# A change to a kernel

A Trainium2 kernel in raw Bass. Each change is traced through the code before it is run; then its result is given, and at the end why.

## The inputs

From the reference program:

~~~python
D_MODEL = 1024
BATCH = 1
SEQ = 1024
DEPTH = 1
DEC_BATCH = 1
DEC_SEQ = 64
PAST_LEN = 2048
CHUNK = 64
Q_BLOCK = 128
MIX_WIDTH = D_MODEL
DIFF_WIDTH = MIX_WIDTH // 2
SB_WIDTH = MIX_WIDTH - DIFF_WIDTH
DIFF_HEADS = 4
DIFF_QK_DIM = 64
DIFF_V_DIM = DIFF_WIDTH // DIFF_HEADS
DIFF_QK_WIDTH = DIFF_HEADS * 2 * DIFF_QK_DIM
SB_HEADS = 8
SB_HEAD_DIM = SB_WIDTH // SB_HEADS
IN_WIDTH = 2 * DIFF_QK_WIDTH + DIFF_WIDTH + 3 * SB_WIDTH
D_FF = -(-8 * D_MODEL // (3 * 256)) * 256
RMS_EPS = 1e-6
NEG_INF = -1e30
kernel_name = 'hymba_diff_stickbreak_stream_step'
_drawn_inputs = setup_inputs
def setup_inputs(seed: int = 0) -> dict:
    key = jax.random.key(seed)
    ks = jax.random.split(key, 20)
    f32 = jnp.float32
    nrm = lambda k, shape, scale: jax.random.normal(k, shape, f32) * scale
    return {
        'x_prompt': nrm(ks[0], (BATCH, SEQ, D_MODEL), 1.0),
        'x_sample': nrm(ks[1], (DEC_BATCH, DEC_SEQ, D_MODEL), 1.0),
        'cache_diff_k': nrm(ks[2], (DEPTH, DEC_BATCH, PAST_LEN, DIFF_HEADS, 2 * DIFF_QK_DIM), 1.0),
        'cache_diff_v': nrm(ks[3], (DEPTH, DEC_BATCH, PAST_LEN, DIFF_HEADS, DIFF_V_DIM), 1.0),
        'cache_sb_k': nrm(ks[4], (DEPTH, DEC_BATCH, PAST_LEN, SB_HEADS, SB_HEAD_DIM), 1.0),
        'cache_sb_v': nrm(ks[5], (DEPTH, DEC_BATCH, PAST_LEN, SB_HEADS, SB_HEAD_DIM), 1.0),
        'norm_attn_g': 1.0 + nrm(ks[6], (DEPTH, D_MODEL), 0.02),
        'w_in': nrm(ks[7], (DEPTH, D_MODEL, IN_WIDTH), D_MODEL ** -0.5),
        'lambda_q1': nrm(ks[8], (DEPTH, DIFF_QK_DIM), 0.1),
        'lambda_k1': nrm(ks[9], (DEPTH, DIFF_QK_DIM), 0.1),
        'lambda_q2': nrm(ks[10], (DEPTH, DIFF_QK_DIM), 0.1),
        'lambda_k2': nrm(ks[11], (DEPTH, DIFF_QK_DIM), 0.1),
        'diff_subln_g': 1.0 + nrm(ks[12], (DEPTH, DIFF_V_DIM), 0.02),
        'w_out': nrm(ks[13], (DEPTH, MIX_WIDTH, D_MODEL), MIX_WIDTH ** -0.5),
        'norm_ffn_g': 1.0 + nrm(ks[14], (DEPTH, D_MODEL), 0.02),
        'w_gate': nrm(ks[15], (DEPTH, D_MODEL, D_FF), D_MODEL ** -0.5),
        'w_up': nrm(ks[16], (DEPTH, D_MODEL, D_FF), D_MODEL ** -0.5),
        'w_down': nrm(ks[17], (DEPTH, D_FF, D_MODEL), D_FF ** -0.5),
        'norm_final_g': 1.0 + nrm(ks[18], (D_MODEL,), 0.02),
    }
def setup_inputs(seed=0):
    import zlib
    import numpy as np
    out = dict(_drawn_inputs(seed))
    spreads = {}
    factors = {'norm_attn_g': 2.734,
     'lambda_k1': 8.0,
     'lambda_q2': 8.0,
     'diff_subln_g': 6.046,
     'norm_ffn_g': 4.566,
     'norm_final_g': 8.402,
     'cache_diff_k': 8.0,
     'cache_diff_v': 8.0}
    for name, (base, spread) in spreads.items():
        noise = np.random.default_rng([zlib.crc32(name.encode()), seed]).standard_normal(out[name].shape)
        drawn = base * np.exp(spread * noise) if base else spread * noise
        out[name] = __import__('jax').numpy.asarray(drawn.astype(out[name].dtype))
    for name, factor in factors.items():
        out[name] = (out[name] * factor).astype(out[name].dtype)
    return out
~~~

## The kernel

This version passes the check below. Parts that the changes do not touch are left out, as marked.

~~~python
import itertools
import math
from contextlib import ExitStack
import concourse.bass as bass
from concourse import mybir
F32 = mybir.dt.float32
F32R = mybir.dt.float32r
ALU = mybir.AluOpType
ACT = mybir.ActivationFunctionType
AX = mybir.AxisListType
P = 128
CHUNK = 64
# ... lines 13 to 15 left out
BANK = 512
# ... lines 17 to 25 left out
def rstd_pool(nc, pool, ms, sumsq, rstd, neg_half, width, done, count):
    nc.gpsimd.tensor_scalar(ms, sumsq, 1.0 / width, EPS, ALU.mult, ALU.add).then_inc(done, 1)
    pool.wait_ge(done, 2 * count + 1)
    nc.gpsimd.tensor_tensor(rstd, ms, neg_half, ALU.pow).then_inc(done, 1)
def project(nc, t):
    tiles = token_tiles(t["seq"], t["dec"])
    dec = t["dec"]
    NT, T = len(tiles), t["seq"] + dec
    D = t["x_prompt"].shape[1]
    KD = D // P
    NG = t["w_in"].shape[1] // BANK
    w_in = t["w_in"].rearrange("(k p) n -> p k n", p=P)
    with ExitStack() as ctx:
        def sbuf(name, shape, dtype=F32):
            return ctx.enter_context(nc.sbuf_tensor(name, shape, dtype))
        def psum(name, shape):
            return ctx.enter_context(nc.psum_tensor(name, shape, F32))
        def sem(name):
            return ctx.enter_context(nc.semaphore(name))
        x_sb = sbuf("x_sb", [P, 3, D])
        xn = sbuf("xn", [P, 2, D])
        squares = sbuf("squares", [P, D])
        g_sb = sbuf("g_sb", [P, D])
# ... lines 49 to 51 left out
        nT_hi = sbuf("nT_hi", [P, KD, T + dec], F32R)
        nT_lo = sbuf("nT_lo", [P, KD, T], F32R)
        w_raw = sbuf("w_raw", [P, 2, KD, BANK])
        w_hi, w_lo = ([t["shared"][:, (2 * b + a) * KD * BANK:(2 * b + a + 1) * KD * BANK]
                       .rearrange("p (k n) -> p k n", k=KD) for b in range(2)] for a in range(2))
        out_sb = t["staging"][:, 0:4 * BANK].rearrange("p (s n) -> p s n", n=BANK)
# ... lines 58 to 77 left out
        early = g_sb[:, 0:6 * CHUNK].rearrange("p (j n) -> p j n", n=CHUNK)
# ... lines 79 to 83 left out
        def _(sp):
# ... lines 85 to 89 left out
            for i in range(NT):
# ... lines 91 to 95 left out
                if i == 0:
                    sp.dma_start(g_sb[:], t["norm_attn_g"].partition_broadcast(P)).then_inc(g_loaded, 16)
# ... lines 98 to 109 left out
            for slot, kind in zip(t["raw_order"], "qk"):
                sp.dma_start(t["staging"][:, slot * BANK:(slot + 1) * BANK].rearrange("p (i n) -> p i n", n=P),
# ... lines 112 to 114 left out
        def _(pool):
            def split_w(g):
                for k in range(0, KD, 1 if g else 2):
# ... lines 118 to 120 left out
                    nc.gpsimd.tensor_tensor(w_lo[g % 2][:, k], w_raw[:, g % 2, k],
                                            w_hi[g % 2][:, k].bitcast(F32), ALU.subtract).then_inc(w_lo_done, 1)
# ... lines 123 to 132 left out
        def _(act):
            def square(i):
                n = tiles[i][1]
                act.wait_ge(x_loaded[i % 3], 16 * (i // 3 + 1))
                norm_rows_act(nc, act, x_sb[0:n, i % 3], squares[0:n], sumsq[0:n, i:i + 1], squared, i)
# ... lines 138 to 145 left out
            def evacuate(m):
# ... lines 147 to 150 left out
                nc.scalar.copy(out_sb[0:n, m % 4], ps_proj[0:n, m % 4]).then_inc(evacuated, 1)
# ... lines 152 to 154 left out
            for i in range(NT):
# ... lines 156 to 158 left out
                for j in range(2):
                    q = 2 * i + j
                    act.wait_ge(turned, q + 1)
                    nc.scalar.copy(nT_hi[:, 4 * j:4 * j + 4, t0:t0 + n], ps_turn[:, q % 4, :, 0:n]).then_inc(n_hi, 1)
# ... lines 163 to 170 left out
        def _(dve):
            def split_w(g):
# ... lines 173 to 175 left out
                for k in range(KD):
                    nc.vector.tensor_copy(w_hi[g % 2][:, k], w_raw[:, g % 2, k]).then_inc(w_hi_done, 1)
            def norm(i):
# ... lines 179 to 184 left out
                nc.vector.scalar_tensor_tensor(xn[0:n, i % 2], x_sb[0:n, i % 3], rstd[0:n, i:i + 1], g_sb[0:n],
                                               ALU.mult, ALU.mult).then_inc(normed, 1)
            def split_n(i):
                t0, n = tiles[i]
                for j in range(2):
                    q = 2 * i + j
                    dve.wait_ge(n_hi, q + 1)
                    dst = nT_hi[:, 4 * j:4 * j + 4, T:T + n] if i == NT - 1 else nT_lo[:, 4 * j:4 * j + 4, t0:t0 + n]
                    nc.vector.tensor_tensor(dst, ps_turn[:, q % 4, :, 0:n],
                                            nT_hi[:, 4 * j:4 * j + 4, t0:t0 + n].bitcast(F32),
                                            ALU.subtract).then_inc(n_lo, 1)
            def sum_sample(g):
                m = g * NT + NT - 1
                dve.wait_ge(evacuated, m + 1)
                nc.vector.tensor_tensor(out_sb[0:dec, m % 4], ps_proj[dec:2 * dec, m % 4], out_sb[0:dec, m % 4],
                                        ALU.add).then_inc(summed, 1)
            norm(0)
            for half in range(2):
                dve.wait_ge(w_first_loaded[half], 16)
                for k in range(half * KD // 2, (half + 1) * KD // 2):
                    nc.vector.tensor_copy(w_hi[0][:, k], w_raw[:, 0, k]).then_inc(w_hi_done, 1)
                    if k % 2:
                        dve.wait_ge(w_hi_done, k + 1)
                        nc.vector.tensor_tensor(w_lo[0][:, k], w_raw[:, 0, k], w_hi[0][:, k].bitcast(F32),
                                                ALU.subtract).then_inc(w_lo_first, 1)
# ... lines 210 to 221 left out
            for j in range(2):
                nc.vector.tensor_tensor_reduce(lam_prod[:, j], lambdas[:, 2 * j], lambdas[:, 2 * j + 1],
                                               1.0, 0.0, ALU.mult, ALU.add, t["lam"][:, j:j + 1]).then_inc(t["lam_dve"], 1)
        @block.tensor
        def _(pe):
# ... lines 227 to 238 left out
            def multiply_sample(g):
                m = g * NT + NT - 1
                wide, narrow = ps_proj[:, m % 4], ps_proj[0:dec, m % 4]
                for k in range(KD):
                    both = nT_hi[:, k, T - dec:T + dec]
                    b_hi, b_lo = w_hi[g % 2][:, k], w_lo[g % 2][:, k]
# ... lines 245 to 252 left out
            for g in range(NG):
                for i in range(NT):
# ... lines 255 to 267 left out
                    for k in range(KD):
# ... lines 269 to 273 left out
                        b_hi, b_lo = w_hi[g % 2][:, k], w_lo[g % 2][:, k]
# ... lines 275 to 282 left out
    t0, n = token_tiles(t["seq"], t["dec"])[i]
# ... lines 284 to 290 left out
def attend(nc, t):
    seq, dec, past = t["seq"], t["dec"], t["past"]
    NU, ND, SPU = 8, 4, 5
    NSTEP, SB0 = NU * SPU, ND * SPU
# ... lines 295 to 303 left out
    RAW, RING, ZS, AT, LAG, POS = 6, 4, 4, 4, 2, 5
# ... lines 305 to 325 left out
    def blocks(x):
# ... lines 327 to 331 left out
    def groups(x):
        sizes = (4, 4, 3, 3, 3) if is_sample(x) else (3, 3, 3) if is_diff(x) else (4, 4, 4, 4, 2)
        ends = list(itertools.accumulate(sizes))
        return [blocks(x)[b - a:b] for a, b in zip(sizes, ends)]
# ... lines 336 to 350 left out
    for u in range(NU):
# ... lines 352 to 359 left out
    KD = t["w_out"].shape[0] // P
# ... lines 361 to 400 left out
    with ExitStack() as ctx:
        def sbuf(name, shape, dtype=F32):
            return ctx.enter_context(nc.sbuf_tensor(name, shape, dtype))
        def psum(name, shape):
            return ctx.enter_context(nc.psum_tensor(name, shape, F32))
        def sem(name):
            return ctx.enter_context(nc.semaphore(name))
# ... lines 408 to 420 left out
        raw = t["staging"][:].rearrange("p (s i n) -> p s i n", s=RAW, n=P)
# ... lines 422 to 472 left out
        def _(sp):
# ... lines 474 to 562 left out
            for i in iterations:
# ... lines 564 to 566 left out
                if i % SPU == 1 and 0 <= (i + 4) // SPU < NU:
# ... lines 568 to 570 left out
                if i == NSTEP - 1:
                    sp.wait_ge(wo_lo_done, 2 * KD)
                    sp.wait_ge(prep_turned, PREPS * NU)
                    sp.wait_ge(shifted, VPIECES * (NU - ND))
# ... lines 575 to 580 left out
        def _(pool):
# ... lines 582 to 603 left out
            def split_w_out(n):
# ... lines 605 to 607 left out
                nc.gpsimd.tensor_tensor(t["wo_lo"][part], raw[:, slot_of(raw_of["wout", n])].rearrange("p a b -> p (a b)"),
                                        t["wo_hi"][part].bitcast(F32), ALU.subtract).then_inc(wo_lo_done, 1)
# ... lines 610 to 613 left out
        def _(act):
            nc.scalar.preload_act_table_set("natural_log_exp_and_others")
            def prepare(piece):
# ... lines 617 to 622 left out
                if what == "k":
                    nc.scalar.copy(kT_hi[u % 2][:, place:place + PP], src).then_inc(prep_hi, 1)
# ... lines 625 to 627 left out
                else:
# ... lines 629 to 631 left out
                    nc.scalar.copy(kT_hi[u % 2][:, place:place + dec], src[:, P:P + dec]).then_inc(prep_hi, 1)
# ... lines 633 to 656 left out
            def collect(x, g):
# ... lines 658 to 662 left out
                last = nc.scalar.copy(aT[:, G % AT, 0:f], ps_aT[:, G % 2, 0:f])
                if f < len(bl):
                    m = bl[f][4]
                    last = nc.scalar.copy(aT[0:m, G % AT, f], ps_aT[0:m, G % 2, f])
# ... lines 667 to 709 left out
        def _(dve):
            def prepare(piece):
# ... lines 712 to 715 left out
                if what == "k":
                    nc.vector.tensor_tensor(kT_lo[u % 2][:, place:place + PP], src,
                                            kT_hi[u % 2][:, place:place + PP].bitcast(F32),
                                            ALU.subtract).then_inc(prep_lo, 1)
                elif what == "q":
                    nc.vector.scalar_tensor_tensor(qT_lo[u % 2][:, place:place + PP], src, QSCALE,
                                                   qT_hi[u % 2][:, place:place + PP].bitcast(F32), ALU.mult,
                                                   ALU.subtract).then_inc(prep_lo, 1)
                else:
                    for a in HALVES:
                        part = (slice(a, a + CHUNK), slice(a, a + CHUNK))
                        nc.vector.scalar_tensor_tensor(qS_lo[u % 2][part], src[a:a + CHUNK, 0:dec], QSCALE,
                                                       qS_hi[u % 2][part].bitcast(F32), ALU.mult, ALU.subtract)
                    nc.vector.tensor_tensor(kT_lo[u % 2][:, place:place + dec], src[:, P:P + dec],
                                            kT_hi[u % 2][:, place:place + dec].bitcast(F32),
                                            ALU.subtract).then_inc(prep_lo, 1)
# ... lines 732 to 749 left out
            def read_scores(x, j):
# ... lines 751 to 763 left out
                for h in range(banks(x)):
# ... lines 765 to 775 left out
                    nc.vector.tensor_tensor_reduce(z(x, h * HALF + off + a, m), ps_z[:, (e + h) % RING, 0:m], table,
                                                   1.0, start, ALU.add, ALU.min,
# ... lines 778 to 780 left out
            def combine(x, r):
# ... lines 782 to 799 left out
                nc.vector.scalar_tensor_tensor(z(x, off, n), z(x, HALF + off, n), ratio[:, x % 4, r:r + 1],
                                               z(x, off, n), ALU.mult, ALU.add).then_inc(ready, 1)
# ... lines 802 to 815 left out
            def shift(piece):
# ... lines 817 to 822 left out
                if rows >= P:
                    cur = v[u % 2][:, place:place + rows // P]
                    nc.vector.tensor_tensor(cur, raw[:, slot_of(e)], cur, ALU.subtract).then_inc(shifted, 1)
                else:
                    cur = v[u % 2][0:rows, place]
                    nc.vector.tensor_tensor(cur, raw[0:rows, slot_of(e), 0], cur, ALU.subtract).then_inc(shifted, 1)
            def split_w_out(n):
                k, j = divmod(n, 2)
                e = raw_of["wout", n]
                if n == 0:
                    dve.wait_ge(scored, seg0[SPU * (NU - 1)])
# ... lines 834 to 836 left out
            def negative_lambda():
                dve.wait_ge(lam_act, 1)
                nc.vector.tensor_tensor(lam[:, 4:5], lam[:, 3:4], lam[:, 2:3], ALU.subtract).then_inc(lam_dve, 1)
                dve.wait_ge(lam_dve, 3)
                nc.vector.tensor_scalar(lam[:, 5:6], lam[:, 4:5], -LAM_INIT, None, ALU.add).then_inc(lam_dve, 1)
# ... lines 842 to 884 left out
        def _(pe):
# ... lines 886 to 898 left out
            def prepare(piece):
# ... lines 900 to 902 left out
                bank = bank_of["prep", piece]
                pe.wait_ge(raw_loaded[slot_of(e)], raw_landed[e])
                release(bank)
                ps = ps_z[:, bank % RING]
# ... lines 907 to 958 left out
            def values(G):
# ... lines 960 to 974 left out
                for i, (r, k, h, _, m) in enumerate(groups(x)[g]):
                    w = aT[0:m, G % AT, i]
                    n = parts(x)[r][2]
                    first, final = k == 0, (k + 1) * P >= n
                    val = v[u % 2][0:m, (NB if is_sample(x) else 0) + k]
                    out = ps_o[:, x % 2]
                    if is_diff(x):
                        last = nc.tensor.matmul(out[:, r * P:(r + 1) * P], w, val, start=first, stop=final)
                    elif is_sample(x):
                        for a in HALVES:
                            last = nc.tensor.matmul(out[a:a + CHUNK, 0:dec], val[:, a:a + CHUNK], w[:, a:a + CHUNK],
                                                    start=first, stop=final)
                    else:
                        a = h * CHUNK
                        last = nc.tensor.matmul(out[a:a + CHUNK, r * P:(r + 1) * P], val[:, a:a + CHUNK], w,
                                                start=first, stop=final)
# ... lines 991 to 1010 left out
def mix(nc, t):
    tiles = token_tiles(t["seq"], t["dec"])
    NT = len(tiles)
    D = t["x_prompt"].shape[1]
    KD = D // P
    DW = t["mixed1"].shape[1]
    NH = DW // P
    HK = KD // 2
    wo_hi, wo_lo = t["wo_hi"], t["wo_lo"]
    lam = t["lam"]
    with ExitStack() as ctx:
        def sbuf(name, shape, dtype=F32):
            return ctx.enter_context(nc.sbuf_tensor(name, shape, dtype))
        def psum(name, shape):
            return ctx.enter_context(nc.psum_tensor(name, shape, F32))
        def sem(name):
            return ctx.enter_context(nc.semaphore(name))
# ... lines 1028 to 1036 left out
        g_sb = sbuf("g3", [P, D])
# ... lines 1038 to 1063 left out
        n_out = sem("n_out")
        h_stored = t["h_stored"]
        n_hi, n_lo, sums = t["n_hi"], t["n_lo"], t["sums"]
        raw_n, part_hi, part_lo = t["raw_n"], t["part_hi"], t["part_lo"]
        TH, near = t["half"], t["seq"] - t["half"]
        block = ctx.enter_context(nc.Block())
        @block.sync
        def _(sp):
            def load_h(j):
                m = tiles[j][1]
                if j >= 3:
                    sp.wait_ge(h_stored[j % 3], 16 * (j // 3))
                    sp.wait_ge(normed, j - 2)
                sp.dma_start(h_ring[0:m, j % 3], split_rows(tiles, t["x_prompt"], t["x_sample"], j)) \
                    .then_inc(h_loaded[j], 16)
            sp.dma_start(subln[:], t["diff_subln_g"].partition_broadcast(P)).then_inc(subln_loaded, 16)
            sp.dma_start(g_sb[:], t["norm_ffn_g"].partition_broadcast(P)).then_inc(g_loaded, 16)
            for s in range(4):
                sp.wait_ge(t["o_stored"][s], 32 * len(range(s, 40, 4)))
            for i in range(3):
                load_h(i)
            for i in range(2, NT):
# ... lines 1086 to 1093 stand in the diff
        @block.gpsimd
        def _(pool):
            def head_norm(i):
                n = tiles[i][1]
                pool.wait_ge(combined, 5 * i + 2)
                rstd_pool(nc, pool, head_ms[0:n, i], head_sq[0:n, i], head_rstd[0:n, i],
                          t["neg_half"][0:n, 0:NH], P, head_rstd_done, i)
            def row_norm(i):
                n = tiles[i][1]
                pool.wait_ge(squared, i + 1)
                rstd_pool(nc, pool, ms[0:n, i:i + 1], sumsq[0:n, i:i + 1], rstd[0:n, i:i + 1],
                          t["neg_half"][0:n, 0:1], D, rstd_done, i)
            head_norm(0)
            head_norm(1)
            for i in range(NT + 1):
                if i >= 1:
                    row_norm(i - 1)
                if i + 2 < NT:
                    head_norm(i + 2)
                if i in (6, 7):
                    k = i - 6
                    pool.wait_ge(n_hi, k + 1)
                    nc.gpsimd.tensor_tensor(part_lo[k], raw_n[k][0], part_hi[k].bitcast(F32),
                                            ALU.subtract).then_inc(n_lo, 1)
        @block.scalar
        def _(act):
            def split_m(i):
# ... lines 1121 to 1124 left out
                nc.scalar.copy(mT_hi[:, i % 2, HK:, 0:n], ms_raw[:, i % 2, :, 0:n]).then_inc(m_hi, 1)
                act.wait_ge(turned, i + 1)
                nc.scalar.copy(mT_hi[:, i % 2, 0:HK, 0:n], ps_m[:, i % 2, :, 0:n]).then_inc(m_hi, 1)
            split_m(0)
            for i in range(NT + 1):
                if i + 1 < NT:
                    split_m(i + 1)
                if i >= 1:
# ... lines 1133 to 1139 left out
                    for j in range(2):
                        act.wait_ge(n_turned, 2 * (i - 1) + j + 1)
                        for h, col, a, m in halves_of(t0, n, TH):
                            last = nc.scalar.copy(raw_n[j][h][:, :, col:col + m], ps_n[:, j, :, a:a + m])
                        last.then_inc(n_out, 1)
                    if i == 6:
                        act.wait_ge(n_out, 10)
                        for k in range(2):
                            nc.scalar.copy(part_hi[k], raw_n[k][0]).then_inc(n_hi, 1)
        @block.vector
        def _(dve):
            def combine(i):
# ... lines 1152 to 1154 left out
                squares = squares_m[0:n]
                dve.wait_ge(m_loaded[i % 2], m_landed(i))
                if i == NT - 1:
                    nc.vector.tensor_tensor(d, m1[0:n], d, ALU.add).then_inc(lam_combined, 1)
# ... lines 1159 to 1161 left out
                nc.vector.tensor_tensor(squares, d, d, ALU.mult).then_inc(combined, 1)
                dve.wait_ge(combined, 5 * i + 1)
                nc.vector.tensor_reduce(head_sq[0:n, i], squares.rearrange("p (h v) -> p h v", h=NH),
                                        AX.X, ALU.add).then_inc(combined, 1)
# ... lines 1166 to 1176 left out
            def split_m(i):
# ... lines 1178 to 1180 left out
                nc.vector.tensor_tensor(lo[:, HK:], ms_raw[:, i % 2, :, 0:n],
                                        mT_hi[:, i % 2, HK:, 0:n].bitcast(F32), ALU.subtract).then_inc(m_lo, 1)
                dve.wait_ge(m_hi, 2 * i + 2)
                nc.vector.tensor_tensor(lo[:, 0:HK], ps_m[:, i % 2, :, 0:n],
                                        mT_hi[:, i % 2, 0:HK, 0:n].bitcast(F32), ALU.subtract).then_inc(m_lo, 1)
            def add(i):
                n = tiles[i][1]
                for j in range(2):
# ... lines 1189 to 1191 left out
                    if i == NT - 1:
                        nc.vector.tensor_tensor(hh, ps_h[n:2 * n, m % 4], hh, ALU.add).then_inc(lows_added, 1)
                        dve.wait_ge(lows_added, j + 1)
                    nc.vector.tensor_tensor(hh, ps_h[0:n, m % 4], hh, ALU.add).then_inc(h_added, 1)
            def norm(i):
                n = tiles[i][1]
                dve.wait_ge(rstd_done, 2 * (i + 1))
                nc.vector.scalar_tensor_tensor(xn[0:n], h_ring[0:n, i % 3], rstd[0:n, i:i + 1], g_sb[0:n],
                                               ALU.mult, ALU.mult).then_inc(normed, 1)
            def first_sums():
# ... lines 1202 to 1204 left out
                nc.vector.tensor_tensor(b11, b12, b11, ALU.subtract).then_inc(sums, 1)
            def second_sums():
                dve.wait_ge(sums, 1)
                nc.vector.tensor_tensor(t["spare"][:, :, 0:near], raw_n[1][1][:, :, 0:near], raw_n[0][0][:, :, 0:near],
                                        ALU.subtract).then_inc(sums, 1)
# ... lines 1210 to 1212 left out
            for i in range(NT + 1):
                if i == NT:
                    first_sums()
                if i >= 1:
                    dve.wait_ge(h_loaded[i - 1], 16)
                    add(i - 1)
# ... lines 1219 to 1229 left out
        def _(pe):
            def turn_m(i):
# ... lines 1232 to 1235 left out
                for k in range(HK):
# ... lines 1237 to 1285 left out
def feed(nc, t):
    seq, dec = t["seq"], t["dec"]
    tiles = token_tiles(seq, dec)
    NT, T = len(tiles), seq + dec
    D = t["x_prompt"].shape[1]
    KD = D // P
    HK = KD // 2
    TH = t["half"]
    near = seq - TH
    CW = TH // 2
    WIDTH = HK * TH
    NF = t["w_gate"].shape[1] // P
    NU = NF
    NPROD = 7
    M = NPROD * NU
    RING = 6
    G = NF // 2
    NY = 2 * NT
    AREAS = 7
    with ExitStack() as ctx:
        def sbuf(name, shape, dtype=F32):
            return ctx.enter_context(nc.sbuf_tensor(name, shape, dtype))
        def psum(name, shape):
            return ctx.enter_context(nc.psum_tensor(name, shape, F32))
        def sem(name):
            return ctx.enter_context(nc.semaphore(name))
        staging, shared, blocks, raw_n, spare = t["staging"], t["shared"], t["blocks"], t["raw_n"], t["spare"]
        part_late = sbuf("part_late", [P, 2 * WIDTH], F32R)
        areas = t["areas"] + [part_late[:]]
        part_hi, part_lo = ([x[:, s * WIDTH:(s + 1) * WIDTH].rearrange("p (k n) -> p k n", k=HK) for x in areas]
                            for s in range(2))
        IN_SHARED = (shared.shape[1] - 6 * WIDTH) // (2 * HK * P)
        ring_more = sbuf("ring_more", [P, (RING - IN_SHARED) * 2 * HK * P], F32R)
        def ring_slot(s):
            x, s = (shared[:, 6 * WIDTH:], s) if s < IN_SHARED else (ring_more, s - IN_SHARED)
# ... lines 1321 to 1328 stand in the diff
        gate = blocks[:, 3 * WIDTH:3 * WIDTH + 4 * TH].rearrange("p (b n) -> p b n", n=TH)
        hidden = blocks[:, 4 * WIDTH:4 * WIDTH + 4 * TH].rearrange("p (b n) -> p b n", n=TH)
        ps = psum("ps_up", [P, 4, 2, BANK])
        ps_y = ps[:].rearrange("p a b n -> p (a b) n")
        def bank(u, s):
            return ps[:, (NPROD * u + s) % 4, :, 0:CW]
# ... lines 1335 to 1343 stand in the diff
            return x[:, hi:hi + T + dec], x[:, lo:lo + T - dec], x[:, w_hi:w_hi + D], x[:, w_lo:w_lo + D]
        sumsq = sbuf("sumsq4", [P, NT])
        ms = sbuf("ms4", [P, NT])
        rstd = sbuf("rstd4", [P, NT])
        n_hi, n_lo, sums = t["n_hi"], t["n_lo"], t["sums"]
        pair_loaded = t["pair_loaded"]
        w_sums = sem("w_sums")
        w_hi_done = sem("w_hi_done4")
        w_lo_done = sem("w_lo_done4")
        multiplied = sem("multiplied4")
        first_done = sem("first_done")
        gate_done = sem("gate_done")
        c11_done = sem("c11_done")
        p165_done = sem("p165_done")
        p16_done = sem("p16_done")
        p167_done = sem("p167_done")
        c22_done = sem("c22_done")
        c21_done = sem("c21_done")
# ... lines 1362 to 1369 stand in the diff
        wd_lo_done = sem("wd_lo_done")
        h_loaded = [sem(f"h_back{i}") for i in range(NT)]
        g_loaded = sem("g_loaded4")
        y_done = sem("y_done")
        y_added = sem("y_added")
        lows_added = sem("lows_added4")
        squared = sem("squared4")
        rstd_done = sem("rstd_done4")
        y_normed = sem("y_normed")
        y_stored = sem("y_stored")
        block = ctx.enter_context(nc.Block())
        def raw_parts(u):
            x = pair_raw[u % 2]
            return x[:, 0:HK, 0:P], x[:, HK:, 0:P], x[:, 0:HK, P:], x[:, HK:, P:]
        def product_source(m):
            u, s = divmod(m, NPROD)
            a11, a12, a21, a22 = raw_parts(u)
            return ((a11, 0), (a12, 0), (s2, 2), (s1, 1), (a21, 3), (a22, 0), (s4, 4))[s]
        def done(u, s):
            return NPROD * u + s + 1
        @block.sync
        def _(sp):
            def load(u):
                if u == 1:
                    sp.wait_ge(n_lo, 3)
                    sp.wait_ge(sums, 6)
                elif u >= 2:
                    sp.wait_ge(w_lo_done, NPROD * (u - 2) + 6)
                    sp.wait_ge(w_sums, 4 * (u - 1))
                load_pair(t, sp, u, pair_raw[u % 2])
            def store_hidden(p):
                sp.wait_ge(hidden_done, p + 1)
                dst = t["hT_dram"].rearrange("(f p) n -> p f n", p=P)[:, 2 * p:2 * p + 2]
                sp.dma_start(dst, hidden.rearrange("p (f b) n -> p f (b n)", f=2)).then_inc(hidden_stored, 16)
# ... lines 1404 to 1417 stand in the diff
                    sp.wait_ge(n_lo, AREAS)
                if i == 4:
                    sp.wait_ge(w_lo_done, M)
                if i == 6:
                    sp.wait_ge(hidden_done, NU // 2)
                if i == 8:
                    sp.wait_ge(hidden_stored, 16 * (NU // 2))
                sp.wait_ge(t["h_stored"][i % 3], 16 * (i // 3 + 1))
                sp.dma_start(h_all[0:n, i], t["h_dram"][t0:t0 + n, :]).then_inc(h_loaded[i], 16)
            load(1)
            for p in range(NU // 2):
                for u in (2 * p + 2, 2 * p + 3):
                    if u < NU:
                        load(u)
                if p == NU // 2 - 1:
                    for i in range(4):
                        load_h(i)
                    load_f(0)
# ... lines 1436 to 1448 stand in the diff
                sp.dma_start(split_rows(tiles, t["y_prompt"], t["y_sample"], i), h_all[0:n, i]) \
                    .then_inc(y_stored, 16)
            sp.wait_ge(y_stored, 16 * NT)
        @block.gpsimd
        def _(pool):
            for m in range(M):
                pool.wait_ge(w_hi_done, m + 1)
                w_hi, w_lo = ring[m % RING]
                nc.gpsimd.tensor_tensor(w_lo, product_source(m)[0], w_hi.bitcast(F32),
                                        ALU.subtract).then_inc(w_lo_done, 1)
# ... lines 1459 to 1470 stand in the diff
                rstd_pool(nc, pool, ms[0:n, i:i + 1], sumsq[0:n, i:i + 1], rstd[0:n, i:i + 1],
                          t["neg_half"][0:n, 0:1], D, rstd_done, i)
        @block.scalar
        def _(act):
            def split_w(m):
                u, s = divmod(m, NPROD)
                src, needs = product_source(m)
                act.wait_ge(pair_loaded[u % 2], 16 * (u // 2 + 1))
                if needs:
                    act.wait_ge(w_sums, 4 * u + needs)
                if m == IN_SHARED:
                    for i in range(3):
                        act.wait_ge(t["h_stored"][i], 16 * len(range(i, NT, 3)))
                if m >= RING:
                    act.wait_ge(multiplied, m - RING + 1)
                nc.scalar.copy(ring[m % RING][0], src).then_inc(w_hi_done, 1)
            def split_n(k):
                src = (spare, raw_n[0][0], raw_n[0][1], raw_n[1][0], raw_n[1][1])[k - 2]
                if k < 6:
                    act.wait_ge(sums, (4, 3, 5, 6)[k - 2])
                nc.scalar.copy(part_hi[k], src).then_inc(n_hi, 1)
            def keep_first(u):
# ... lines 1493 to 1499 stand in the diff
            def split_f(f):
                hT_hi, _, w_hi, _ = area(f)
                if f < AREAS:
# ... lines 1503 to 1512 stand in the diff
            split_w(2)
            split_n(3)
            split_w(3)
            for n in range(M):
                u, s = divmod(n, NPROD)
                if s == 0:
                    keep_first(u)
                if u == 0 and s in (0, 1, 2):
                    split_n(4 + s)
                if n + RING - 2 < M:
                    split_w(n + RING - 2)
                if s == 1 and u % 2 == 1:
                    gate_values(u - 1)
            for f in range(NF):
                split_f(f)
            act.wait_ge(wd_lo_done, NF)
            for i in range(NT):
                n = tiles[i][1]
                act.wait_ge(y_added, NY * (G - 1) + 2 * (i + 1))
                norm_rows_act(nc, act, h_all[0:n, i], squares[0:n], sumsq[0:n, i:i + 1], squared, i)
        @block.vector
        def _(dve):
            def sum_n(k):
                rest = slice(near, TH)
                b11, b12, b21, b22 = raw_n[0][0], raw_n[0][1], raw_n[1][0], raw_n[1][1]
                if k == 0:
                    nc.vector.tensor_tensor(b11[:, :, rest], b12[:, :, rest], b11[:, :, rest],
                                            ALU.subtract).then_inc(sums, 1)
                elif k == 1:
                    dve.wait_ge(sums, 3)
                    nc.vector.tensor_tensor(spare[:, :, rest], b22[:, :, rest], b11[:, :, rest],
                                            ALU.subtract).then_inc(sums, 1)
                elif k == 2:
                    dve.wait_ge(sums, 3)
                    nc.vector.tensor_tensor(b12, b22, b12, ALU.subtract).then_inc(sums, 1)
                else:
                    dve.wait_ge(n_lo, 2)
                    dve.wait_ge(sums, 4)
                    nc.vector.tensor_tensor(b21, b21, spare, ALU.subtract).then_inc(sums, 1)
            def split_n(k):
                src = (spare, raw_n[0][0], raw_n[0][1], raw_n[1][0], raw_n[1][1])[k - 2]
                dve.wait_ge(n_hi, k + 1)
                nc.vector.tensor_tensor(part_lo[k], src, part_hi[k].bitcast(F32), ALU.subtract).then_inc(n_lo, 1)
            def sum_w(u, k):
                a11, a12, a21, a22 = raw_parts(u)
                if k == 0:
                    dve.wait_ge(pair_loaded[u % 2], 16 * (u // 2 + 1))
                if u and k != 2:
                    dve.wait_ge(w_lo_done, NPROD * (u - 1) + (4, 3, None, 7)[k])
                if k in (1, 3):
                    dve.wait_ge(w_sums, 4 * u + (1 if k == 1 else 2))
                if k == 2:
                    dve.wait_ge(w_sums, 4 * u + 1)
                dst, x, y, op = ((s1, a21, a22, ALU.add), (s2, s1, a11, ALU.subtract),
                                 (a21, a11, a21, ALU.subtract), (s4, a12, s2, ALU.subtract))[k]
                nc.vector.tensor_tensor(dst, x, y, op).then_inc(w_sums, 1)
            def out(u):
                return hidden if u % 2 else gate
            def sum_12(u):
                dve.wait_ge(multiplied, done(u, 1))
                dve.wait_ge(first_done, u + 1)
                if u == 0:
                    dve.wait_ge(n_lo, 4)
                if u == 1:
                    dve.wait_ge(n_lo, 5)
                if u % 2 == 0 and u >= 2:
# ... lines 1579 to 1588 stand in the diff
                nc.vector.tensor_tensor(two(out(u)[:, 2]), bank(u, 4), two(out(u)[:, 1]),
                                        ALU.add).then_inc(p167_done, 1)
            def sum_165(u):
                c12 = two(out(u)[:, 1])
                nc.vector.tensor_tensor(c12, bank(u, 3), c12, ALU.add).then_inc(p165_done, 1)
            def sum_1675(u):
                dve.wait_ge(p167_done, u + 1)
                nc.vector.tensor_tensor(two(out(u)[:, 3]), bank(u, 3), two(out(u)[:, 2]),
                                        ALU.add).then_inc(c22_done, 1)
            def sum_1674(u):
                dve.wait_ge(multiplied, done(u, 5))
                c21 = two(out(u)[:, 2])
                nc.vector.tensor_tensor(c21, bank(u, 5), c21, ALU.add).then_inc(c21_done, 1)
            def sum_1653(u):
                dve.wait_ge(multiplied, done(u, 6))
                dve.wait_ge(p165_done, u + 1)
                c12 = two(out(u)[:, 1])
                nc.vector.tensor_tensor(c12, bank(u, 6), c12, ALU.add).then_inc(c12_done, 1)
            def hidden_values(u):
                dve.wait_ge(gate_done, u // 2 + 1)
                dve.wait_ge(c12_done, u + 1)
                nc.vector.tensor_tensor(hidden, hidden, gate, ALU.mult).then_inc(hidden_done, 1)
            def add_tile(g, i):
# ... lines 1612 to 1614 left out
                for j in range(2):
# ... lines 1616 to 1618 left out
                    if i == NT - 1:
                        nc.vector.tensor_tensor(hh, ps_y[n:2 * n, (4 + y) % 8], hh, ALU.add).then_inc(lows_added, 1)
                        dve.wait_ge(lows_added, 2 * g + j + 1)
                    nc.vector.tensor_tensor(hh, ps_y[0:n, (4 + y) % 8], hh, ALU.add).then_inc(y_added, 1)
            def final_norm(i):
                n = tiles[i][1]
                dve.wait_ge(rstd_done, 2 * (i + 1))
                nc.vector.scalar_tensor_tensor(h_all[0:n, i], h_all[0:n, i], rstd[0:n, i:i + 1], g_sb[0:n],
# ... lines 1627 to 1636 left out
            for u in range(NU):
# ... lines 1638 to 1643 left out
                elif u + 1 < NU:
# ... lines 1645 to 1653 left out
                if u + 1 < NU:
                    sum_w(u + 1, 2)
                sum_1674(u)
                if u + 1 < NU:
# ... lines 1658 to 1671 left out
        def _(pe):
            def product(u, s):
                m = NPROD * u + s
                if m >= 4:
                    old, r = divmod(m - 4, NPROD)
                    read = (first_done, c11_done, p16_done, c22_done, p167_done, c21_done, c12_done)[r]
# ... lines 1678 to 1681 left out
                w_hi, w_lo = ring[m % RING]
                for c in range(2):
                    cols = slice(c * CW, (c + 1) * CW)
                    res = bank(u, s)[:, c]
                    for k in range(HK):
                        x_hi, x_lo = part_hi[s][:, k, cols], part_lo[s][:, k, cols]
                        nc.tensor.matmul(res, w_hi[:, k], x_hi, start=(k == 0), stop=False)
                        nc.tensor.matmul(res, w_hi[:, k], x_lo, start=False, stop=False)
                        last = nc.tensor.matmul(res, w_lo[:, k], x_hi, start=False, stop=(k == HK - 1))
                last.then_inc(multiplied, 1)
            def free_bank(y):
                if y < 2:
                    pe.wait_ge(c22_done, NU)
                elif y < 4:
                    pe.wait_ge(p167_done, NU)
                elif y < 6:
                    pe.wait_ge(c21_done, NU)
                elif y < 8:
                    pe.wait_ge(c12_done, NU)
                else:
                    pe.wait_ge(y_added, y - 7)
            def down(g):
                fs = (2 * g, 2 * g + 1)
                for f in fs:
                    pe.wait_ge(h_lo, f + 1)
                    pe.wait_ge(h_lo_s, f + 1)
                    pe.wait_ge(wd_lo_done, f + 1)
                for i in range(NT):
                    t0, n = tiles[i]
                    for j in range(2):
# ... lines 1712 to 1715 left out
                        for f in fs:
                            hT_hi, hT_lo, w_hi, w_lo = area(f)
                            b_h, b_l = w_hi[:, cols], w_lo[:, cols]
                            start, stop = f == fs[0], f == fs[1]
                            if i == NT - 1:
                                both = hT_hi[:, t0:t0 + 2 * n]
# ... lines 1722 to 1728 left out
                            nc.tensor.matmul(res, hT_hi[:, t0:t0 + n], b_h, start=start, stop=False)
                            nc.tensor.matmul(res, hT_hi[:, t0:t0 + n], b_l, start=False, stop=False)
                            last = nc.tensor.matmul(res, hT_lo[:, t0:t0 + n], b_h, start=False, stop=stop)
                        last.then_inc(y_done, 1)
            for u in range(NU):
# ... lines 1734 to 1737 left out
def encoder_step(nc, t):
    D = t["x_prompt"].shape[1]
    tiles = token_tiles(t["seq"], t["dec"])
    T = t["seq"] + t["dec"]
    with (
        nc.sbuf_tensor("ident", [P, P], F32) as ident,
        nc.sbuf_tensor("neg_half", [P, 4], F32) as neg_half,
        nc.sbuf_tensor("lam", [P, 8], F32) as lam,
        nc.semaphore("lam_dve") as lam_dve,
        nc.sbuf_tensor("staging", [P, 3 * D], F32) as staging,
        nc.sbuf_tensor("shared", [P, 2 * D * D // P], F32R) as shared,
# ... lines 1749 to 1756 left out
    ):
# ... lines 1758 to 1761 left out
        t.update(ident=ident, neg_half=neg_half, lam=lam, staging=staging, shared=shared)
        half = D // 2
        t["md"] = staging[:, 0:D].rearrange("p (s n) -> p s n", s=2)
        t["ms_raw"] = staging[:, D:2 * D].rearrange("p (s k n) -> p s k n", s=2, n=P)
        t["m1"] = staging[0:t["dec"], 2 * D:2 * D + half]
        t["squares_m"] = staging[:, 2 * D + half:3 * D]
        t["mixedT"] = nc.dram_tensor("mixedT", (half, T), F32, kind="Internal").ap()
# ... lines 1769 to 1772 left out
        t["h_dram"] = nc.dram_tensor("h_dram", (T, D), F32, kind="Internal").ap()
        t["hT_dram"] = nc.dram_tensor("hT_dram", (t["w_gate"].shape[1], T), F32, kind="Internal").ap()
# ... lines 1775 to 1792 left out
        TH, HK = T // 2, D // P // 2
        WIDTH = HK * TH
        with (
            nc.sbuf_tensor("blocks", [P, 5 * WIDTH], F32) as blocks,
            nc.sbuf_tensor("parts_early", [P, 6 * WIDTH], F32R) as parts_early,
        ):
            def block_of(i):
                return blocks[:, i * WIDTH:(i + 1) * WIDTH].rearrange("p (k n) -> p k n", k=HK)
            t["raw_n"] = [[block_of(3), block_of(4)], [block_of(0), block_of(1)]]
            t["spare"], t["blocks"], t["half"] = block_of(2), blocks, TH
# ... lines 1803 to 1805 left out
            t["part_hi"], t["part_lo"] = ([x[:, s * WIDTH:(s + 1) * WIDTH].rearrange("p (k n) -> p k n", k=HK)
                                           for x in areas] for s in range(2))
            t["pair_raw"] = [staging[:, 0:2 * D].rearrange("p (k n) -> p k n", k=D // P),
                             blocks[:, 2 * WIDTH:2 * WIDTH + 2 * D].rearrange("p (k n) -> p k n", k=D // P)]
            mix(nc, t)
            feed(nc, t)
_INS = ['x_prompt', 'x_sample', 'cache_diff_k', 'cache_diff_v', 'cache_sb_k', 'cache_sb_v', 'norm_attn_g', 'w_in',
        'lambda_q1', 'lambda_k1', 'lambda_q2', 'lambda_k2', 'diff_subln_g', 'w_out', 'norm_ffn_g', 'w_gate', 'w_up',
        'w_down', 'norm_final_g']
_OUTS = ['y_prompt', 'y_sample', 'prompt_diff_k', 'prompt_diff_v', 'prompt_sb_k', 'prompt_sb_v',
         'sample_diff_k', 'sample_diff_v', 'sample_sb_k', 'sample_sb_v']
def kernel(**inputs):
# ... lines 1818 to 1822 left out
    seq, dec, past, D = xp.shape[1], xs.shape[1], ck.shape[2], xp.shape[2]
    half = D // 2
    two_d = {"x_prompt": (seq, D), "x_sample": (dec, D), "w_in": inputs["w_in"].shape[1:],
             "w_out": inputs["w_out"].shape[1:], "w_gate": inputs["w_gate"].shape[1:],
             "w_up": inputs["w_up"].shape[1:], "w_down": inputs["w_down"].shape[1:]}
# ... lines 1828 to 1865 left out
~~~

## The check

Each version is built for the chip and then run in the instruction-level simulator with its race detector on. The run must end, and the outputs must be finite and agree with the reference within bounds. A version can fail by a data race, a semaphore race, a deadlock, NaN or inf, wrong values, a read of memory that it has not written, or a refusal by the build. The simulator fills memory that was never written with NaN and refuses most reads of bytes that still belong to an earlier tile. The race detector takes semaphore waits and drains, with what follows from them, as order. Queue order serves between TensorE's matmuls and transposes, except in the row-tile case below; on another engine it does not order a compute instruction's write after an earlier compute instruction's read, whatever the distance. It also counts as data races, when nothing orders them, two engines on one PSUM bank and 32-partition quadrant, reads included; two matmuls from different row tiles of one tiling mode into one bank and quadrant; and two Pool instructions in which different Q7 cores both read or both write the same 16 partitions, the cores being counted from each operand's start partition. A wait on an engine's compute instruction covers its earlier compute instructions. Most reads of SBUF or PSUM bytes last written under another tensor's name are refused, padding included.

## Change 1, to the kernel above

~~~diff
--- before.py
+++ after.py
@@ -1086,8 +1086,8 @@
                 sp.wait_ge(turned, i - 1)
                 sp.wait_ge(m_lo, 2 * (i - 1))
                 load_mixed(t, sp, i)
-                if i + 1 < NT:
-                    load_h(i + 1)
+                if i >= 3:
+                    load_h(i)
             sp.wait_ge(turned, NT)
             sp.wait_ge(m_lo, 2 * NT)
             load_pair(t, sp, 0, t["pair_raw"][0])
@@ -1321,8 +1321,9 @@
             return [x[:, (2 * s + a) * HK * P:(2 * s + a + 1) * HK * P].rearrange("p (k n) -> p k n", k=HK)
                     for a in range(2)]
         ring = [ring_slot(s) for s in range(RING)]
-        first = sbuf("first", [P, TH])
-        s4 = sbuf("s4", [P, HK, P])[:]
+        aux = sbuf("aux", [P, TH + HK * P])
+        first = aux[:, 0:TH]
+        s4 = aux[:, TH:].rearrange("p (k n) -> p k n", n=P)
         s1, s2 = (staging[:, 2 * D + a * HK * P:2 * D + (a + 1) * HK * P].rearrange("p (k n) -> p k n", k=HK)
                   for a in range(2))
         pair_raw = t["pair_raw"]
@@ -1335,9 +1336,15 @@
         def two(x):
             return x.rearrange("p (c n) -> p c n", c=2)
         h_all = blocks[:, 0:NT * D].rearrange("p (i n) -> p i n", n=D)
-        g_sb = blocks[:, NT * D:(NT + 1) * D]
-        wd_raw, hT_raw = staging[:, 0:D], staging[:, D:D + T]
-        squares = staging[:, 0:D]
+        squares, g_sb = staging[:, 0:D], staging[:, D:2 * D]
+        def hT_place(f):
+            return 1 if f and f % 2 == 0 else 0
+        def hT_count(f):
+            return f // 2 if hT_place(f) else (f + 3) // 2
+        def hT_raw(f):
+            return blocks[:, NT * D:NT * D + T] if hT_place(f) else staging[:, D:D + T]
+        def wd_raw(f):
+            return aux[:, 0:D] if f % 2 else staging[:, 0:D]
         def area(f):
             x = areas[f % AREAS]
             hi, lo, w_hi, w_lo = itertools.accumulate((0, T + dec, T - dec, D))
@@ -1362,8 +1369,8 @@
         c12_done = sem("c12_done")
         hidden_done = sem("hidden_done")
         hidden_stored = sem("hidden_stored")
-        hT_loaded = sem("hT_loaded")
-        wd_loaded = sem("wd_loaded")
+        hT_loaded = [sem(f"hT_loaded{i}") for i in range(2)]
+        wd_loaded = [sem(f"wd_loaded{i}") for i in range(2)]
         f_hi = sem("f_hi")
         h_lo = sem("h_lo")
         h_lo_s = sem("h_lo_s")
@@ -1404,14 +1411,21 @@
             def load_f(f):
                 if f == 0:
                     sp.wait_ge(w_lo_done, M)
-                else:
+                if f == 1:
                     sp.wait_ge(h_lo, f)
                     sp.wait_ge(h_lo_s, f)
+                if f == 2:
+                    sp.wait_ge(hidden_stored, 16 * (NU // 2))
+                if f >= 3:
+                    sp.wait_ge(h_lo, f - 1)
+                    sp.wait_ge(h_lo_s, f - 1)
                 sp.wait_ge(hidden_stored, 16 * (f // 2 + 1))
-                sp.dma_start(hT_raw, t["hT_dram"][f * P:(f + 1) * P, :]).then_inc(hT_loaded, 16)
-                if f:
-                    sp.wait_ge(wd_lo_done, f)
-                sp.dma_start(wd_raw, t["w_down"][f * P:(f + 1) * P, :]).then_inc(wd_loaded, 16)
+                sp.dma_start(hT_raw(f), t["hT_dram"][f * P:(f + 1) * P, :]).then_inc(hT_loaded[hT_place(f)], 16)
+                if f == 1:
+                    sp.wait_ge(p16_done, NU)
+                if f >= 2:
+                    sp.wait_ge(wd_lo_done, f - 1)
+                sp.dma_start(wd_raw(f), t["w_down"][f * P:(f + 1) * P, :]).then_inc(wd_loaded[f % 2], 16)
             def load_h(i):
                 t0, n = tiles[i]
                 if i == 0:
@@ -1436,13 +1450,13 @@
                     load_h(4)
                     load_h(5)
                     load_f(1)
-                    load_f(2)
                 store_hidden(p)
             for i in range(6, NT):
                 load_h(i)
+            for f in range(2, NF):
+                load_f(f)
+            sp.wait_ge(h_lo, NF)
             sp.dma_start(g_sb, t["norm_final_g"].partition_broadcast(P)).then_inc(g_loaded, 16)
-            for f in range(3, NF):
-                load_f(f)
             for i in range(NT):
                 n = tiles[i][1]
                 sp.wait_ge(y_normed, i + 1)
@@ -1459,12 +1473,12 @@
             for f in range(NF):
                 hT_hi, hT_lo, w_hi, w_lo = area(f)
                 pool.wait_ge(f_hi, 2 * f + 1)
-                nc.gpsimd.tensor_tensor(hT_hi[:, T:], hT_raw[:, seq:], hT_hi[:, seq:T].bitcast(F32),
+                nc.gpsimd.tensor_tensor(hT_hi[:, T:], hT_raw(f)[:, seq:], hT_hi[:, seq:T].bitcast(F32),
                                         ALU.subtract).then_inc(h_lo_s, 1)
-                nc.gpsimd.tensor_tensor(hT_lo, hT_raw[:, 0:seq], hT_hi[:, 0:seq].bitcast(F32),
+                nc.gpsimd.tensor_tensor(hT_lo, hT_raw(f)[:, 0:seq], hT_hi[:, 0:seq].bitcast(F32),
                                         ALU.subtract).then_inc(h_lo, 1)
                 pool.wait_ge(f_hi, 2 * f + 2)
-                nc.gpsimd.tensor_tensor(w_lo, wd_raw, w_hi.bitcast(F32), ALU.subtract).then_inc(wd_lo_done, 1)
+                nc.gpsimd.tensor_tensor(w_lo, wd_raw(f), w_hi.bitcast(F32), ALU.subtract).then_inc(wd_lo_done, 1)
             for i in range(NT):
                 n = tiles[i][1]
                 pool.wait_ge(squared, i + 1)
@@ -1493,7 +1507,7 @@
                 if u >= 1:
                     act.wait_ge(p16_done, u)
                 act.wait_ge(multiplied, done(u, 0))
-                nc.scalar.copy(two(first[:]), bank(u, 0)).then_inc(first_done, 1)
+                nc.scalar.copy(two(first), bank(u, 0)).then_inc(first_done, 1)
             def gate_values(u):
                 act.wait_ge(c12_done, u + 1)
                 nc.scalar.activation(gate, gate, ACT.Silu).then_inc(gate_done, 1)
@@ -1503,10 +1517,10 @@
                     act.wait_ge(multiplied, done(NU - 1, f))
                 else:
                     act.wait_ge(y_done, NY * ((f - AREAS) // 2 + 1))
-                act.wait_ge(hT_loaded, 16 * (f + 1))
-                nc.scalar.copy(hT_hi[:, 0:T], hT_raw).then_inc(f_hi, 1)
-                act.wait_ge(wd_loaded, 16 * (f + 1))
-                nc.scalar.copy(w_hi, wd_raw).then_inc(f_hi, 1)
+                act.wait_ge(hT_loaded[hT_place(f)], 16 * hT_count(f))
+                nc.scalar.copy(hT_hi[:, 0:T], hT_raw(f)).then_inc(f_hi, 1)
+                act.wait_ge(wd_loaded[f % 2], 16 * (f // 2 + 1))
+                nc.scalar.copy(w_hi, wd_raw(f)).then_inc(f_hi, 1)
             split_w(0)
             split_w(1)
             split_n(2)
@@ -1579,10 +1593,10 @@
                     dve.wait_ge(hidden_done, u // 2)
                 if u % 2 == 1 and u >= 3:
                     dve.wait_ge(hidden_stored, 16 * (u // 2))
-                nc.vector.tensor_tensor(two(out(u)[:, 0]), bank(u, 1), two(first[:]), ALU.add).then_inc(c11_done, 1)
+                nc.vector.tensor_tensor(two(out(u)[:, 0]), bank(u, 1), two(first), ALU.add).then_inc(c11_done, 1)
             def sum_16(u):
                 dve.wait_ge(multiplied, done(u, 2))
-                nc.vector.tensor_tensor(two(out(u)[:, 1]), bank(u, 2), two(first[:]), ALU.add).then_inc(p16_done, 1)
+                nc.vector.tensor_tensor(two(out(u)[:, 1]), bank(u, 2), two(first), ALU.add).then_inc(p16_done, 1)
             def sum_167(u):
                 dve.wait_ge(multiplied, done(u, 4))
                 dve.wait_ge(p16_done, u + 1)
~~~

### Trace

1. The hunks, in the diff's order.
   - `mix` SP: `load_h(i + 1)` for `i + 1 < NT` becomes `load_h(i)` for `i >= 3`. Touches `h_ring`, `h_loaded`, `normed`, `h_stored`.
   - `first` and `s4` become slices of one tensor `aux`.
   - `g_sb` moves from `blocks` to `staging[:, D:2 * D]`. `hT_raw` and `wd_raw` become two-place functions, with `hT_place` and `hT_count`.
   - `hT_loaded` and `wd_loaded` become two semaphores each.
   - `load_f` gets new waits.
   - `load_f(2)` moves out of the pair loop. `g_sb` loads last, after `h_lo >= NF`.
   - Pool and ACT use the new functions and waits, and `first[:]` becomes `first`.

2. Constants: D = 1024, seq = 1024, dec = 64, T = 1088 and NT = 9. D_FF = 11·256 = 2816, so NF = NU = 22. M = 154, G = 11, NY = 18, TH = 544, HK = 4 and WIDTH = 2176.

3. `mix` loads. Before, i = 2..7 loaded tiles 3..8; now i = 3..8 load tiles 3..8, so each is still loaded once.
   - Does the later place close a cycle? `load_h(3)` now follows `turned >= 2`, `m_lo >= 4` and `load_mixed(3)`. Those waits need the turn and split of tiles 0 and 1, while `add(3)` needs products of tile 3, which come later.
   - At i = 8, `load_h(8)` needs `turned >= 7`, `m_lo >= 14` and `normed >= 6`, that is `norm(5)`. All of these precede what `add(8)` serves. No cycle shows.

4. Did `load_mixed(i)` rely on the waits of an earlier `load_h(i)`? It used to follow `normed >= i - 2`; now it follows `normed >= i - 3`.
   - Its slots in `md` and `ms_raw` alternate by i % 2. For i = 4, `turned >= 3` covers the turn of tile 2, and `m_lo >= 6` covers both splits of tile 2. The ACT reads are covered because DVE's split waits on `m_hi`.
   - `h_ring` is a different tensor, whose own waits stand inside `load_h`. The body of `load_mixed` is left out, but its visible buffers are guarded by turn and split.

5. `aux` has 544 + 512 = 1056 columns, 4224 bytes, equal to 2176 + 2048 before. `aux[:, TH:]` is 512 wide and rearranges to 4 × 128. ACT writes `first` and DVE writes `s4`, each before its readers and now under the name `aux`. Nothing grows.

6. Ranges. `wd_raw(odd)` is `aux` 0..1024, inside 1056. `hT_raw` at place 1 is `blocks` 9216..10304, inside 10880. `h_all` ends at 9216, so it only touches. Place 0 is `staging` 1024..2112, as before, and `wd_raw(even)` is `staging` 0..1024.

7. Counts. Place 0 holds f = 0, 1, 3, ..., 21, and `hT_count` gives 1, 2, 3, ..., 12. Place 1 holds f = 2, 4, ..., 20, and it gives 1, ..., 10. `wd_loaded[f % 2]` waits 16·(f // 2 + 1): f = 0 gives 16, f = 1 gives 16, f = 2 gives 32 and f = 21 gives 176, which is 11 loads. All match.

8. f = 0. `w_lo_done >= 154` frees `staging` 0..2112. Its overlap with `s1` at 2048..2112 is closed too. ACT's last `s1` copy precedes `w_hi_done`, and DVE's read of `s1` into `s2` precedes the `w_sums` that ACT awaited.

9. f = 1. `h_lo >= 1` and `h_lo_s >= 1` free place 0 after f = 0; ACT's read is covered because Pool waited for `f_hi >= 1`.
   - Is `aux` free for the weight load? `sum_12(21)` and `sum_16(21)` are the last readers of `first`, and `p16_done >= 22` covers both on DVE. ACT's `keep_first(21)` precedes `sum_12(21)` by `first_done`.
   - `s4` is last read by ACT and Pool at m = 153, covered by the SP's earlier `w_lo_done >= 154`. DVE's last write of it precedes that ACT read through `w_sums`. The whole range is closed.

10. Can that wait hang, since it stands before `store_hidden(10)`? `sum_16(21)` follows `sum_12(21)`, which needs `hidden_stored >= 160`: stores 0..9, all issued in earlier trips. The f = 0 split on ACT needs the end of the product loop and `gate_values(20)`, not store 10. The SP therefore gets through.

11. f = 2. Place 1 overlaps `hidden` (8704..10880). `hidden_stored >= 176` means that all eleven stores have finished reading it, and each followed its `hidden_done`. `gate` ends at 8704. The weight goes to `staging` 0..1024 after `wd_lo_done >= 1`, which covers f = 0's Pool read and, through `f_hi >= 2`, ACT's.

12. Middle and last trips.
    - f = 3: place 0 last held f = 1, needing `h_lo >= 2`, and the wait is f - 1 = 2. `aux` last held f = 1, and `wd_lo_done >= 2` covers it.
    - f = 4: place 1 held f = 2; `h_lo >= 3`, `wd_lo_done >= 3`.
    - f = 21: place 0 held f = 19; `h_lo >= 20`, `wd_lo_done >= 20`.
    - DRAM: f = 1 needs store 0 and gets 16. From f = 2 on, every store is complete.

13. Semaphore ambiguity. The Trainium skill's DMA page warns that two DMAs in flight on one semaphore can satisfy a wait early. For `wd_loaded[1]`, f = 3 is issued only after Pool finished f = 1, after ACT saw the first 16. For `hT_loaded[0]`, f = 1 follows `h_lo >= 1` and f = 3 follows `h_lo >= 2`. For `hT_loaded[1]`, f = 4 follows `h_lo >= 3`. Only one is in flight per semaphore.

14. `g_sb` now overlays place 0, whose last user is f = 21. `h_lo >= 22` covers Pool's two reads, the `h_lo_s` one standing earlier on that engine, and ACT's copy through `f_hi`. `squares` at `staging` 0..1024 is disjoint from it, and ACT writes it only after `wd_lo_done >= 22`.

15. Could the late `g_sb` load hang the end? `h_lo >= 22` needs `area(21)`, freed by `y_done >= 144`, hence eight groups of `down` and their `add_tile` on DVE. That works if DVE's `g_loaded` wait stands after those adds. The line is left out; its only reader shown is `final_norm`, which also needs `rstd_done` after all adds of its tile. The printed lines show no cycle.

16. Operands. Pool reads and writes SBUF only, with F32 sources at partition 0 on all sides. `hT_raw(f)[:, seq:]` is 64 wide and matches `hT_hi[:, T:]`. The `load_f(2..21)` loop stands after `load_h(8)`, whose waits are already satisfiable, so adds and loads feed each other.

17. Weighing. No printed line leaves a buffer unguarded. The riskiest new access is the f = 1 weight load over `first` and `s4`, closed by `sp.wait_ge(p16_done, NU)` together with the earlier `w_lo_done >= M`. The remaining doubt is the unseen position of DVE's `g_loaded` wait. The forecast is a pass.

Verdict before the run: it passes the check (chance of passing: 84 in 100).

### Result

The version passed the check.

## Why change 1 passed

A near version failed with a semaphore race:

~~~text
SemaphoreRace: Activation (I-10539) waits for semaphore $218 hT_loaded >= 48, which can be met by SP (I-9288) (incremented it to 48) and also by SP (I-9294) (incremented it to 64): on hardware the wait may pass after either.
~~~

From that version to this one (the hunks that bear on the fault; 4 others are left out):

~~~diff
--- before.py
+++ after.py
@@ -1336,8 +1337,13 @@
             return x.rearrange("p (c n) -> p c n", c=2)
         h_all = blocks[:, 0:NT * D].rearrange("p (i n) -> p i n", n=D)
-        wd_raw = staging[:, 0:D]
         squares, g_sb = staging[:, 0:D], staging[:, D:2 * D]
+        def hT_place(f):
+            return 1 if f and f % 2 == 0 else 0
+        def hT_count(f):
+            return f // 2 if hT_place(f) else (f + 3) // 2
         def hT_raw(f):
-            return blocks[:, NT * D:NT * D + T] if f and f % 2 == 0 else staging[:, D:D + T]
+            return blocks[:, NT * D:NT * D + T] if hT_place(f) else staging[:, D:D + T]
+        def wd_raw(f):
+            return aux[:, 0:D] if f % 2 else staging[:, 0:D]
         def area(f):
             x = areas[f % AREAS]
@@ -1364,6 +1370,6 @@
         hidden_done = sem("hidden_done")
         hidden_stored = sem("hidden_stored")
-        hT_loaded = sem("hT_loaded")
-        wd_loaded = sem("wd_loaded")
+        hT_loaded = [sem(f"hT_loaded{i}") for i in range(2)]
+        wd_loaded = [sem(f"wd_loaded{i}") for i in range(2)]
         f_hi = sem("f_hi")
         h_lo = sem("h_lo")
@@ -1415,8 +1421,10 @@
                     sp.wait_ge(h_lo_s, f - 1)
                 sp.wait_ge(hidden_stored, 16 * (f // 2 + 1))
-                sp.dma_start(hT_raw(f), t["hT_dram"][f * P:(f + 1) * P, :]).then_inc(hT_loaded, 16)
-                if f:
-                    sp.wait_ge(wd_lo_done, f)
-                sp.dma_start(wd_raw, t["w_down"][f * P:(f + 1) * P, :]).then_inc(wd_loaded, 16)
+                sp.dma_start(hT_raw(f), t["hT_dram"][f * P:(f + 1) * P, :]).then_inc(hT_loaded[hT_place(f)], 16)
+                if f == 1:
+                    sp.wait_ge(p16_done, NU)
+                if f >= 2:
+                    sp.wait_ge(wd_lo_done, f - 1)
+                sp.dma_start(wd_raw(f), t["w_down"][f * P:(f + 1) * P, :]).then_inc(wd_loaded[f % 2], 16)
             def load_h(i):
                 t0, n = tiles[i]
@@ -1510,8 +1518,8 @@
                 else:
                     act.wait_ge(y_done, NY * ((f - AREAS) // 2 + 1))
-                act.wait_ge(hT_loaded, 16 * (f + 1))
+                act.wait_ge(hT_loaded[hT_place(f)], 16 * hT_count(f))
                 nc.scalar.copy(hT_hi[:, 0:T], hT_raw(f)).then_inc(f_hi, 1)
-                act.wait_ge(wd_loaded, 16 * (f + 1))
-                nc.scalar.copy(w_hi, wd_raw).then_inc(f_hi, 1)
+                act.wait_ge(wd_loaded[f % 2], 16 * (f // 2 + 1))
+                nc.scalar.copy(w_hi, wd_raw(f)).then_inc(f_hi, 1)
             split_w(0)
             split_w(1)
~~~

The easiest place to break is the count that ACT waits on once two `hT_raw` buffers let two loads be in flight. `load_f(3)` issues its `hT` load after only `h_lo >= 2`, so it can run beside the load of f = 2.

In the near version both incremented one `hT_loaded`. ACT's wait for f = 2 was `16 * (f + 1)` = 48. The message says that this wait could be met by the increment to 48 or by the one to 64, which by the counts are those of f = 2 and f = 3. The rule is the checker's. The Trainium skill's DMA page gives the chip reason: sixteen engines finish separately, so a later DMA's increments can fill an earlier one's count.

Here f = 2 increments `hT_loaded[1]`, awaited at 16, and f = 3 increments `hT_loaded[0]`, awaited at 48. On `hT_loaded[0]`, f = 3 follows `h_lo >= 2`, reached only after ACT passed the wait at 32. On `hT_loaded[1]`, f = 4 follows `h_lo >= 3`, after ACT passed 16.

`wd_raw` now has two places too, and `wd_loaded[f % 2]` with `sp.wait_ge(wd_lo_done, f - 1)` keeps one load in flight per semaphore. The starting kernel's `hT_loaded` was safe because each load waited for `h_lo >= f`.

The trace in hindsight. The forecast was right. Step 13 decided it: it names shared DMA semaphores as the risk and finds one load in flight on each. Step 7 supplies the matching counts, 12 loads at place 0 and 10 at place 1. It did not spell out the pair f = 2 and f = 3, which the near version's run exposes.



Step 4 rested on the unseen body of `load_mixed`, and step 15 on the unseen place of DVE's `g_loaded` wait. The pass settles both for the simulator: no race appeared in the reordered `mix` loads, and the late `g_sb` load did not hang.

To carry over. When a DMA destination goes from one buffer to two and the consumer waits for each load by its own count, check that each semaphore still has one load in flight: the next load on it must follow, through some wait, either the consumer's wait for the previous one or the previous load's own completion, and the awaited counts must match the loads on that semaphore.
